# A change to a kernel

A Trainium2 kernel in Tile. Each change is traced through the code before it is run; then its result is given, and at the end why.

## The inputs

From the reference program:

~~~python
D_MODEL = 1024
BATCH = 1
SEQ = 256
DEPTH = 2
GRID_W = 64
CTX_LEN = 256
N_MIXERS = 2
N_HEADS = 16
N_KV_HEADS = 4
HEAD_DIM = D_MODEL // N_HEADS
GROUP = N_HEADS // N_KV_HEADS
Q_DIM = N_HEADS * HEAD_DIM
KV_DIM = N_KV_HEADS * HEAD_DIM
WINDOW = 128
BLOCK = 128
ROPE_THETA = 10000.0
ROPE_QUARTER = HEAD_DIM // 4
CONV_WIDTH = 3
D_FF = 2816
N_MOD = 9
RMS_EPS = 1e-6
NEG_INF = -1e30
HALF_STEP = 0.5
kernel_name = 'hybrid_shortconv_swa_macaron_dit'
_drawn_inputs = setup_inputs
def setup_inputs(seed: int = 0) -> dict:
    key = jax.random.key(seed)
    ks = jax.random.split(key, 16)
    n_conv = (DEPTH + 1) // N_MIXERS
    n_attn = DEPTH // N_MIXERS
    def w(k, shape, fan_in, gain=1.0):
        return gain * fan_in ** -0.5 * jax.random.normal(k, shape, jnp.float32)
    return {
        'x': jax.random.normal(ks[0], (BATCH, SEQ, D_MODEL), jnp.float32),
        'c': jax.random.normal(ks[1], (BATCH, D_MODEL), jnp.float32),
        'ctx': jax.random.normal(ks[2], (BATCH, CTX_LEN, D_MODEL), jnp.float32),
        'c_ctx': jax.random.normal(ks[3], (D_MODEL,), jnp.float32),
        'w_mod': w(ks[4], (DEPTH, D_MODEL, N_MOD * D_MODEL), D_MODEL, 0.5),
        'b_mod': 0.02 * jax.random.normal(ks[5], (DEPTH, N_MOD * D_MODEL), jnp.float32),
        'norm_g': 1.0 + 0.05 * jax.random.normal(ks[6], (DEPTH, 6, D_MODEL), jnp.float32),
        'ffn_w_gu': w(ks[7], (DEPTH, 2, D_MODEL, 2 * D_FF), D_MODEL),
        'ffn_w_down': w(ks[8], (DEPTH, 2, D_FF, D_MODEL), D_FF),
        'conv_w_in': w(ks[9], (n_conv, D_MODEL, 3 * D_MODEL), D_MODEL),
        'conv_w': w(ks[10], (n_conv, CONV_WIDTH, D_MODEL), CONV_WIDTH),
        'conv_w_out': w(ks[11], (n_conv, D_MODEL, D_MODEL), D_MODEL),
        'attn_w_qkv': w(ks[12], (n_attn, D_MODEL, Q_DIM + 2 * KV_DIM), D_MODEL),
        'attn_w_o': w(ks[13], (n_attn, Q_DIM, D_MODEL), Q_DIM),
        'attn_sink': 0.5 * jax.random.normal(ks[14], (n_attn, N_HEADS), jnp.float32),
    }
def setup_inputs(seed=0):
    import zlib
    import numpy as np
    out = dict(_drawn_inputs(seed))
    spreads = {}
    factors = {'attn_sink': 8.0}
    for name, (base, spread) in spreads.items():
        noise = np.random.default_rng([zlib.crc32(name.encode()), seed]).standard_normal(out[name].shape)
        drawn = base * np.exp(spread * noise) if base else spread * noise
        out[name] = __import__('jax').numpy.asarray(drawn.astype(out[name].dtype))
    for name, factor in factors.items():
        out[name] = (out[name] * factor).astype(out[name].dtype)
    return out
~~~

## The kernel

This version passes the check below.

~~~python
from contextlib import ExitStack
import numpy as np
import concourse.bass as bass
import concourse.bacc as bacc
import concourse.tile as tile
from concourse import mybir
from concourse.bass_utils import run_bass_kernel_spmd
from concourse.masks import make_identity
F32 = mybir.dt.float32
F32R = mybir.dt.float32r
BF16 = mybir.dt.bfloat16
AF = mybir.ActivationFunctionType
ALU = mybir.AluOpType
AX = mybir.AxisListType
P = 128
D = 1024
KT = D // P
S = 256
N = 2 * S
DFF = 2816
FT = DFF // P
CHUNKS = ((0, 8), (8, 15), (15, 22))
HQ, HKV, HD = 16, 4, 64
GRID_W = 64
EPS = 1e-6
SLOT = 8
RING = 8
RAW = 3
HEAD = 4
AT = (2.3, 3.6, 14.5, 15.7)
X = slice(0, S)
Z = slice(S, N)
ALL = slice(0, N)
MODS = [(0, 1, 1), (0, 0, 1), (0, 2, 1), (0, 4, 1), (0, 3, 1), (0, 5, 1), (0, 7, 1), (0, 6, 1), (0, 8, 1),
        (1, 1, 1), (1, 0, 1), (1, 2, 1), (1, 4, 1), (1, 3, 1), (1, 5, 0), (1, 7, 0), (1, 6, 0), (1, 8, 0)]
def q_perm():
    heads = []
    for t in range(8):
        p, j = divmod(t, 4)
        heads += [8 * p + j, 8 * p + 4 + j]
    return np.concatenate([np.arange(h * HD, (h + 1) * HD) for h in heads])
def tiles_of(w):
    k, m = w.shape
    return w.reshape(k // P, P, m // P, P).transpose(2, 0, 1, 3)
def slots_of(seq):
    n = seq.shape[0]
    return seq.reshape(n // SLOT, SLOT, P, P).transpose(0, 2, 1, 3).reshape(n // SLOT, P, SLOT * P)
def ffn_slots(w_gu, w_down):
    gu = tiles_of(w_gu)
    dn = tiles_of(w_down)
    out = []
    for a, b in CHUNKS:
        out.append(slots_of(np.stack([gu[a:b], gu[FT + a:FT + b]], 1).reshape(-1, P, P)))
        out.append(slots_of(dn[:, a:b].reshape(-1, P, P)))
    return out
def lay_out(i):
    f = np.float32
    w = []
    w += ffn_slots(i["ffn_w_gu"][0, 0], i["ffn_w_down"][0, 0])
    ci = tiles_of(i["conv_w_in"][0]).reshape(3, 8, KT, P, P)
    w.append(slots_of(ci[[1, 2, 0]].transpose(1, 0, 2, 3, 4).reshape(-1, P, P)))
    w.append(slots_of(tiles_of(i["conv_w_out"][0]).reshape(-1, P, P)))
    w += ffn_slots(i["ffn_w_gu"][0, 1], i["ffn_w_down"][0, 1])
    w += ffn_slots(i["ffn_w_gu"][1, 0], i["ffn_w_down"][1, 0])
    qkv = i["attn_w_qkv"][0]
    pm = q_perm()
    w.append(slots_of(tiles_of(np.concatenate([qkv[:, pm], qkv[:, D:D + 256]], 1)).reshape(-1, P, P)))
    v = qkv[:, D + 256:].reshape(2, 4, P, 256).transpose(0, 2, 1, 3).reshape(2, P, 1024)
    w.append(v)
    w.append(slots_of(tiles_of(i["attn_w_o"][0][pm]).reshape(-1, P, P)))
    w += ffn_slots(i["ffn_w_gu"][1, 1], i["ffn_w_down"][1, 1])
    wst = np.concatenate(w, 0)
    wm = i["w_mod"].reshape(2, D, 9, D).transpose(0, 2, 3, 1)
    wm = np.stack([wm[l, c] for l, c, _ in MODS]).reshape(len(MODS), KT, P, D)
    wm[0] = wm[0].reshape(D, D).T.reshape(KT, P, D)
    bm = i["b_mod"].reshape(2, 9, KT, P)
    bm = np.stack([bm[l, c] for l, c, _ in MODS]).transpose(2, 0, 1)
    ng = i["norm_g"].reshape(12, KT, P).transpose(2, 0, 1)
    cw = i["conv_w"][0].reshape(3, KT, P).transpose(2, 0, 1)
    xz = np.concatenate([i["x"][0], i["ctx"][0]], 0).reshape(N, KT, P).transpose(2, 1, 0)
    d = np.arange(HD)
    axis, half, quar = d // 32, (d // 16) % 2, d % 16
    tok = np.arange(S)
    inv = f(10000.0) ** (-(np.arange(16, dtype=f)) / f(16))
    pos = np.stack([(tok // GRID_W).astype(f), (tok % GRID_W).astype(f)])
    ang = pos[axis] * inv[quar][:, None]
    cos = np.tile(np.cos(ang), (2, 1)).astype(f)
    sin = np.tile(np.sin(ang), (2, 1)).astype(f)
    rot = np.zeros((P, P), f)
    for o in range(P):
        if half[o % HD] == 0:
            rot[o + 16, o] = -1.0
        else:
            rot[o - 16, o] = 1.0
    a = np.arange(P)
    m0 = np.where(a[None, :] <= a[:, None], 0.0, -1e30).astype(f)
    m1 = np.where(a[:, None] <= a[None, :], 0.0, -1e30).astype(f)
    cst = np.concatenate([cos, sin, cos * f(HD ** -0.5), sin * f(HD ** -0.5), rot, m0, m1], 1)
    cc = np.stack([i["c"].reshape(D), i["c_ctx"].reshape(D)])
    cp = cc.reshape(2, KT, P).transpose(2, 1, 0)
    vec = np.concatenate([cp.reshape(P, -1), bm.reshape(P, -1), ng.reshape(P, -1), cw.reshape(P, -1)], 1)
    arrays = dict(xz=xz, wst=wst, wmd=wm.reshape(-1, P, D), vec=vec, cst=cst, cc=cc.reshape(1, 2 * D),
                  snk=i["attn_sink"].reshape(1, HQ))
    return {k: np.ascontiguousarray(a) for k, a in arrays.items()}
class Kernel:
    def __init__(self, ctx, tc, a):
        self.tc, self.nc, self.a = tc, tc.nc, a
        nc = self.nc
        ent = ctx.enter_context
        self.cp = ent(tc.tile_pool(name="cp", bufs=1))
        self.ring = ent(tc.tile_pool(name="ring", bufs=RING))
        self.wk = ent(tc.tile_pool(name="wk", bufs=2))
        self.ps = ent(tc.tile_pool(name="ps", bufs=4, space=bass.MemoryType.PSUM))
        self.st = ent(tc.tile_pool(name="st", bufs=2, space=bass.MemoryType.PSUM))
        self.ut = ent(tc.tile_pool(name="ut", bufs=2, space=bass.MemoryType.PSUM))
        self.slot_at = 0
        self.slots = {}
        self.mod_at = 0
        self.mods = {}
        self.mod_due = None
        self.all_raw = 1 << 30
        cp = self.cp
        crow = []
        for v in range(2):
            t = self.ring.tile([1, D], F32, name="crow", tag="wmd", bufs=2)
            nc.sync.dma_start(out=t, in_=a["cc"][:, v * D:(v + 1) * D])
            crow.append(t)
        nvec = a["vec"].shape[1]
        self.vec = cp.tile([P, nvec], F32, name="vec")
        nc.sync.dma_start(out=self.vec, in_=a["vec"])
        n0 = 2 * KT
        nb = n0 + len(MODS) * KT
        self.bm = lambda m: self.vec[:, n0 + m * KT:n0 + (m + 1) * KT]
        self.g = lambda l, j: self.vec[:, nb + (6 * l + j) * KT:nb + (6 * l + j + 1) * KT]
        self.cw = lambda j, m: self.vec[:, nb + 96 + j * KT + m:nb + 96 + j * KT + m + 1]
        self.xra = cp.tile([P, KT, N], F32, name="xr")
        self.xr = [self.xra[:, k] for k in range(KT)]
        nc.sync.dma_start(out=self.xra[:, :, X], in_=a["xz"][:, :, X])
        self.ones = cp.tile([P, P], F32, name="ones")
        nc.gpsimd.memset(self.ones, 1.0)
        self.mean = cp.tile([P, 1], F32, name="mean")
        nc.gpsimd.memset(self.mean, 1.0 / D)
        self.mhalf = cp.tile([P, 2], F32, name="mhalf")
        nc.gpsimd.memset(self.mhalf, -0.5)
        self.ident = cp.tile([P, P], F32, name="ident")
        make_identity(nc, self.ident)
        self.sp = cp.tile([P, KT, 2], F32, name="sp")
        nc.scalar.activation(self.sp.rearrange("p k v -> p (k v)"), self.vec[:, 0:n0], AF.Silu)
        self.sc = [cp.tile([P, D], F32, name=f"sc{v}", tag=f"sc{v}") for v in range(2)]
        self.crow = crow
    def silu_rows(self, v):
        nc = self.nc
        for q in range(2):
            b = self.bank()
            nc.tensor.matmul(b, self.ones[0:1, :], self.crow[v][:, q * 512:(q + 1) * 512], start=True, stop=True)
            nc.scalar.activation(self.sc[v][:, q * 512:(q + 1) * 512], b, AF.Silu)
    def load(self):
        nc, s = self.nc, self.slot_at
        spare = s >= self.all_raw and s % 5 > 2
        self.slot_at += 1
        raw = self.ring.tile([P, SLOT * P], F32, name="raw", **(dict(tag="wmd", bufs=2) if spare else dict(tag="raw", bufs=RAW)))
        sub = nc.gpsimd if s < 4 else nc.vector
        nc.sync.dma_start(out=raw, in_=self.a["wst"][s])
        hi = self.ring.tile([P, SLOT * P], F32R, name="whi", tag="whi")
        lo = self.ring.tile([P, SLOT * P], F32R, name="wlo", tag="wlo")
        nc.scalar.activation(hi, raw, AF.Copy)
        sub.tensor_tensor(lo, raw, hi.bitcast(F32), ALU.subtract)
        return hi, lo
    def wtile(self, base, i):
        s, j = divmod(i, SLOT)
        s += base
        if s not in self.slots:
            assert s == self.slot_at, (s, self.slot_at)
            self.slots = {q: v for q, v in self.slots.items() if q > s - 12}
            self.slots[s] = self.load()
        hi, lo = self.slots[s]
        return hi[:, j * P:(j + 1) * P], lo[:, j * P:(j + 1) * P]
    def mod_fetch(self):
        m, j = divmod(self.mod_at, KT)
        self.mod_at += 1
        wt = self.ring.tile([P, D], F32, name="wmd", tag="wmd", bufs=2)
        self.nc.sync.dma_start(out=wt, in_=self.a["wmd"][m * KT + j])
        self.mod_due = (m, j, wt)
    def mod_step(self, last=False):
        nc = self.nc
        due = self.mod_due
        self.mod_due = None
        if not last:
            self.mod_fetch()
        if due is None:
            return
        m, j, wt = due
        l, c, both = MODS[m]
        if j == 0:
            self.mods[l, c] = [self.cp.tile([P, KT], F32, name=f"mod{l}_{c}_{v}") for v in range(1 + both)]
        for v in range(1 + both):
            self.dot(wt, v, self.bm(m)[:, j:j + 1], self.mods[l, c][v][:, j:j + 1])
        if j == KT - 1:
            for v in range(1 + both):
                t = self.mods[l, c][v]
                if c % 3 == 1:
                    nc.vector.scalar_tensor_tensor(t, t, 1.0, self.g(l, c // 3 * 2), ALU.add, ALU.mult)
                elif c % 3 == 2:
                    nc.vector.scalar_tensor_tensor(t, t, 1.0 if c == 5 else 0.5, self.g(l, c // 3 * 2 + 1),
                                                   ALU.mult, ALU.mult)
    def dot(self, wt, v, b, out):
        junk = self.wk.tile([P, D], BF16, name="junk", tag="junk", bufs=1)
        self.keep(self.nc.vector.tensor_tensor_reduce(junk, wt, self.sc[v], 1.0, b, ALU.mult, ALU.add, out))
    def keep(self, inst):
        self.tc.stamp_issue_order_token(inst.ins, "kept")
    def mods_until(self, n):
        while self.mod_at < n * KT:
            self.mod_step()
        if self.mod_due is not None:
            self.mod_step(True)
    def rms_of(self, parts):
        nc = self.nc
        prb = self.st.tile([P, 512], F32, name="prb", tag="st")
        pst = prb[:, S:S + 2]
        last = len(parts) - 1
        for t in range(2):
            for i, q in enumerate(parts):
                nc.tensor.matmul(pst[:, t:t + 1], q[:, t * P:(t + 1) * P], self.mean, start=i == 0, stop=i == last)
        ms = self.wk.tile([P, 2], F32, name="ms", tag="ms")
        nc.vector.tensor_scalar(ms, pst, EPS, None, ALU.add)
        r = self.wk.tile([P, 2], F32, name="rr", tag="rr")
        nc.gpsimd.tensor_tensor(r, ms, self.mhalf, ALU.pow)
        return prb, r
    def spread(self, prb, r):
        for t in range(2):
            self.nc.tensor.matmul(prb[:, t * P:(t + 1) * P], r[:, t:t + 1].to_broadcast([P, P]), self.ident,
                                  start=True, stop=True)
        return prb[:, :S]
    def half_bank(self):
        return self.ut.tile([P, 512], F32, name="ut", tag="ut")[:, :S]
    def new_h(self):
        self.h = [(self.cp.tile([P, N], F32R, name=f"hh{k}", tag=f"hh{k}"),
                   self.cp.tile([P, N], F32R, name=f"hl{k}", tag=f"hl{k}")) for k in range(KT)]
    def norms(self, v, y, parts, nxt, fold):
        nc = self.nc
        sl = (X, Z)[v]
        pr = self.rms_of(parts)
        yield
        r = self.spread(*pr)
        rb = r.rearrange("p (a s) -> p a s", a=1).to_broadcast([P, 2, S])
        for k in range(0, KT, 2):
            u = self.ut.tile([P, 512], F32, name="ut", tag="ut").rearrange("p (a s) -> p a s", a=2)
            xk = self.xra[:, k:k + 2, sl]
            nc.vector.tensor_mul(u, y[:, k:k + 2, sl], rb)
            nc.vector.tensor_add(xk, xk, u)
            if nxt is None:
                nc.sync.dma_start(out=self.a["out"][k:k + 2].rearrange("k p s -> p k s"), in_=xk)
                continue
            if k == 0:
                acc = sq = self.wk.tile([P, 2, S], F32, name="acc", tag="junk", bufs=1)
            else:
                sq = self.wk.tile([P, 2, S], F32, name="sq", tag="sq")
            nc.scalar.activation(sq, xk, AF.Square)
            if 0 < k < KT - 2:
                nc.gpsimd.tensor_tensor(acc, acc, sq, ALU.add)
        if nxt is None:
            return
        if fold:
            nc.vector.tensor_add(acc, acc, sq)
            nc.vector.tensor_add(acc[:, 0], acc[:, 0], acc[:, 1])
            parts = [acc[:, 0]]
        else:
            parts = [acc[:, 0], acc[:, 1], sq[:, 0], sq[:, 1]]
        yield
        pr = self.rms_of(parts)
        yield
        l, j = nxt
        a, sh = self.mods[l, 3 * j + 1][v], self.mods[l, 3 * j][v]
        r = self.spread(*pr)
        for k in range(KT):
            t = self.half_bank()
            hi, lo = self.h[k]
            nc.vector.scalar_tensor_tensor(t, self.xr[k][:, sl], a[:, k:k + 1], r, ALU.mult, ALU.mult)
            nc.scalar.activation(hi[:, sl], t, AF.Identity, bias=sh[:, k:k + 1])
            nc.vector.scalar_tensor_tensor(lo[:, sl], t, sh[:, k:k + 1], hi[:, sl].bitcast(F32), ALU.add,
                                           ALU.subtract)
    @staticmethod
    def weave(works, chain=None, at=()):
        at, t = list(at), 0.0
        for w in works:
            for us in w:
                t += us
                while at and t >= at[0]:
                    at.pop(0)
                    next(chain, None)
        for _ in chain or ():
            pass
    def groups(self, jobs, sl, rhs, base):
        nc = self.nc
        n = sl.stop - sl.start
        last = len(rhs) - 1
        for i, (rhi, rlo) in enumerate(rhs):
            for pt, w in jobs:
                whi, wlo = self.wtile(base, w + i)
                nc.tensor.matmul(pt[:, :n], whi, rhi[:, sl], start=i == 0, stop=False)
                nc.tensor.matmul(pt[:, :n], wlo, rhi[:, sl], start=False, stop=False)
                nc.tensor.matmul(pt[:, :n], whi, rlo[:, sl], start=False, stop=i == last)
            yield 3 * len(jobs) * n / 2350
    def bank(self):
        return self.ps.tile([P, 512], F32, name="mm", tag="mm")
    def hilo(self, pair, sl, src, sub=None, keep=False):
        hi, lo = pair
        self.nc.scalar.activation(hi[:, sl], src, AF.Copy)
        i = (sub or self.nc.vector).tensor_tensor(lo[:, sl], src, hi[:, sl].bitcast(F32), ALU.subtract)
        if keep:
            self.keep(i)
    def new_act(self, n):
        return [(self.cp.tile([P, N], F32R, name=f"ah{k}", tag=f"ah{k}"),
                 self.cp.tile([P, N], F32R, name=f"al{k}", tag=f"al{k}")) for k in range(n)]
    def new_y(self):
        return self.cp.tile([P, KT, N], F32, name="y", tag="y")
    def gate_up(self, sl, base, ms, act):
        nc = self.nc
        n = sl.stop - sl.start
        banks = [self.bank() for _ in range(2 * len(ms))]
        tiles = [(2 * m + q) * KT for m in ms for q in range(2)]
        if len(ms) == 1 and sl is ALL:
            for b, w in zip(banks, tiles):
                yield from self.groups([(b, w)], sl, self.h, base)
        else:
            for w in tiles:
                self.wtile(base, w)
            yield from self.groups(list(zip(banks, tiles)), sl, self.h, base)
        for i, m in enumerate(ms):
            pg, pu = banks[2 * i:2 * i + 2]
            sg = self.wk.tile([P, N], F32, name="sg", tag="tmp", bufs=3)
            nc.scalar.activation(sg[:, :n], pg[:, :n], AF.Silu)
            pr = self.wk.tile([P, N], F32, name="pr", tag="tmp", bufs=3)
            self.keep(nc.vector.tensor_mul(pr[:, :n], pu[:, :n], sg[:, :n]))
            self.hilo(act[m], sl, pr[:, :n], keep=True)
    def project(self, sl, base, m, nk, act, y, part, fin=None, fold=True):
        nc = self.nc
        n = sl.stop - sl.start
        p = self.bank()
        assert len(act) == nk
        yield from self.groups([(p, m * nk)], sl, act, base)
        ym = y[:, m, sl]
        if part in ("first", "only"):
            nc.scalar.activation(ym, p[:, :n], AF.Copy)
        else:
            self.keep(nc.vector.tensor_add(ym, ym, p[:, :n]))
        if part in ("last", "only"):
            parts, coef = fin
            if m == 0:
                parts.append(self.wk.tile([P, S], F32, name="accy", tag="accy0" if sl is X else "accy1", bufs=1))
                sq = parts[0]
            else:
                sq = self.wk.tile([P, S], F32, name="sqy", tag="sqy")
            nc.scalar.activation(sq, ym, AF.Square)
            if m == KT - 1 and not fold:
                parts.append(sq)
            elif m > 0:
                nc.gpsimd.tensor_tensor(parts[0], parts[0], sq, ALU.add)
            nc.scalar.activation(ym, ym, AF.Copy, scale=coef[:, m:m + 1])
    def tail(self, l, j, xz, base, nk, act, y, part, nxt):
        coef = self.mods[l, 3 * j + 2]
        parts = [[], []]
        if nxt is not None:
            self.new_h()
        works = [[self.project(sl, base, m, nk, act, y, part, (parts[v], coef[v]), xz) for m in range(KT)]
                 for v, sl in enumerate((X, Z)[:1 + xz])]
        self.weave(works[0])
        x = self.norms(0, y, parts[0], nxt, xz)
        if not xz:
            for _ in x:
                pass
            return None
        self.weave(works[1], x, AT)
        return self.norms(1, y, parts[1], nxt, True)
    def pacer(self, nmods, njobs):
        todo = nmods * KT - self.mod_at
        state = [0, 0]
        def pace(weight=1):
            state[0] += weight
            while state[1] < min(todo, -(-todo * state[0] // njobs)):
                self.mod_step()
                state[1] += 1
        return pace
    def ffn(self, l, j, xz, nxt, nmods, pending):
        first = l == 0 and j == 0
        base = 0 if first else self.slot_at
        y = self.new_y()
        full = ALL if xz else X
        pace = self.pacer(nmods, 2 * (22 - (2 if first else HEAD)) + 16)
        for ci, (a, b) in enumerate(CHUNKS):
            nk = b - a
            act = self.new_act(nk)
            m0 = 0
            if ci == 0:
                if first:
                    m0 = 2
                    self.weave([self.gate_up(ALL, base, range(m0), act)])
                elif xz:
                    m0 = HEAD
                    self.weave([self.gate_up(X, base, [m], act) for m in range(m0)], pending, AT)
                    self.weave([self.gate_up(Z, base, [m], act) for m in range(m0)])
            for m in range(m0, nk):
                self.weave([self.gate_up(full, base, [m], act)])
                pace(2)
            base += 2 * nk
            part = ("first", "mid", "last")[ci]
            if ci < 2:
                for m in range(KT):
                    self.weave([self.project(full, base, m, nk, act, y, part)])
                    pace()
            else:
                self.mods_until(nmods)
                rest = self.tail(l, j, xz, base, nk, act, y, part, nxt)
            base += nk
        return rest
    def conv(self, l, nxt, nmods, pending):
        nc = self.nc
        base = self.slot_at
        act = self.new_act(KT)
        y = self.new_y()
        pace = self.pacer(nmods, KT - 2)
        def mix(sl, m, cg, u, b):
            n = sl.stop - sl.start
            hs = slice(sl.start // S, sl.stop // S)
            nh = n // S
            cs = self.wk.tile([P, N], F32, name="sg", tag="tmp", bufs=3)
            nc.scalar.activation(cs[:, :n], cg[:, :n], AF.Copy)
            cu = self.wk.tile([P, 2, S + 2], F32, name="cu", tag="sq")
            nc.gpsimd.memset(cu[:, hs, 0:1], 0.0)
            nc.gpsimd.memset(cu[:, hs, S + 1:S + 2], 0.0)
            v3 = lambda t: t[:, :n].rearrange("p (h s) -> p h s", h=nh)
            nc.vector.tensor_mul(cu[:, hs, 1:S + 1], v3(u), v3(cs))
            t = self.wk.tile([P, N], F32, name="pr", tag="tmp", bufs=3)
            nc.scalar.activation(v3(t), cu[:, hs, 0:S], AF.Identity, scale=self.cw(0, m))
            nc.vector.scalar_tensor_tensor(v3(t), cu[:, hs, 1:S + 1], self.cw(1, m), v3(t), ALU.mult, ALU.add)
            nc.vector.scalar_tensor_tensor(v3(t), cu[:, hs, 2:S + 2], self.cw(2, m), v3(t), ALU.mult, ALU.add)
            nc.vector.tensor_mul(t[:, :n], b[:, :n], t[:, :n])
            self.hilo(act[m], sl, t[:, :n])
        def channel(sl, m):
            ps = [self.bank() for _ in range(3)]
            jobs = [(p, (3 * m + q) * KT) for q, p in enumerate(ps)]
            if sl is ALL:
                for q in jobs:
                    yield from self.groups([q], sl, self.h, base)
            else:
                for _, w in jobs:
                    self.wtile(base, w)
                yield from self.groups(jobs, sl, self.h, base)
            mix(sl, m, *ps)
        m0 = 2
        self.weave([channel(X, m) for m in range(m0)], pending, AT)
        self.weave([channel(Z, m) for m in range(m0)])
        for m in range(m0, KT):
            self.weave([channel(ALL, m)])
            pace()
        base += 3 * KT
        self.mods_until(nmods)
        return self.tail(l, 1, True, base, KT, act, y, "only", nxt)
    def attention(self, l, nxt, nmods, pending):
        nc, cp, wk = self.nc, self.cp, self.wk
        base = self.slot_at
        act = [(cp.tile([P, N], F32R, name=f"ah{k}", tag=f"ah{k}"),
                cp.tile([P, N], F32R, name=f"al{k}", tag=f"al{k}")) for k in range(KT)]
        rt = self.ring.tile([P, 4, S], F32, name="rtab", tag="raw", bufs=RAW)
        nc.sync.dma_start(out=rt, in_=self.a["cst"][:, :4 * S].rearrange("p (a s) -> p a s", a=4))
        rtab = [rt[:, 0:2], rt[:, 2:4]]
        msk = wk.tile([P, 3 * P], F32, name="msk", tag="junk", bufs=1)
        nc.scalar.dma_start(out=msk, in_=self.a["cst"][:, 4 * S:])
        rot = wk.tile([P, P], F32R, name="rot", tag="tmp", bufs=3)
        nc.scalar.activation(rot, msk[:, 0:P], AF.Copy)
        mib = wk.tile([P, 3 * P], BF16, name="mib", tag="tmp", bufs=3)
        mkb, idb = mib[:, :2 * P], mib[:, 2 * P:]
        nc.vector.tensor_copy(mkb, msk[:, P:])
        nc.vector.tensor_copy(idb, self.ident)
        snk = cp.tile([P, HQ], F32, name="snk")
        nc.scalar.dma_start(out=snk, in_=self.a["snk"].partition_broadcast(P))
        kt = []
        for i in range(2):
            t = cp.tile([P, 2, N], F32R, name="kt", tag=f"sc{i}")
            kt.append((t[:, 0], t[:, 1]))
        def rope(p, pair, tab):
            rh = wk.tile([P, S], F32R, name="rh", tag="sqy")
            rl = wk.tile([P, S], F32R, name="rl", tag="accy0", bufs=1)
            self.hilo((rh, rl), X, p[:, X])
            t1 = wk.tile([P, S], F32, name="t1", tag="sq")
            nc.scalar.activation(t1, p[:, X], AF.Copy)
            nc.gpsimd.tensor_tensor(t1, t1, tab[:, 0], ALU.mult)
            yield
            pr = self.bank()
            nc.tensor.matmul(pr[:, X], rot, rh, start=True, stop=False)
            nc.tensor.matmul(pr[:, X], rot, rl, start=False, stop=True)
            t2 = wk.tile([P, S], F32, name="t2", tag="sq")
            nc.vector.tensor_mul(t2, pr[:, X], tab[:, 1])
            nc.gpsimd.tensor_tensor(t1, t1, t2, ALU.add)
            self.hilo(pair, X, t1)
        self.all_raw = base
        turning = []
        def query(t):
            p = self.bank()
            for i, us in enumerate(self.groups([(p, t * KT)], X, self.h, base)):
                if i == 5 and turning:
                    next(turning.pop(), None)
                yield us
            turning.append(rope(p, act[t], rtab[1]))
            next(turning[0])
        def key(i):
            p = self.bank()
            for q, us in enumerate(self.groups([(p, (8 + i) * KT)], ALL, self.h, base)):
                if q == 3 and turning:
                    next(turning.pop(), None)
                yield us
            turning.append(rope(p, kt[i], rtab[0]))
            next(turning[0])
            self.hilo(kt[i], Z, p[:, Z])
        self.weave([query(t) for t in range(8)], pending, AT)
        self.weave([key(i) for i in range(2)])
        base += 10
        vt = cp.tile([P, 2, 4, HKV, P], F32R, name="vt", tag="y")
        vv = [[vt[:, i, t] for t in range(4)] for i in range(2)]
        nc.gpsimd.memset(vt.bitcast(F32), 0.0)
        vps = [self.bank() for _ in range(4)]
        for s in range(2):
            for t in range(4):
                if s == 0 and t == 1:
                    next(turning.pop(), None)
                for q in range(4):
                    k = 4 * s + q
                    if base + s not in self.slots:
                        self.slots[base + s] = self.load()
                    wh, wl = (w[:, q * S:(q + 1) * S] for w in self.slots[base + s])
                    hh, hl = (h[:, t * P:(t + 1) * P] for h in self.h[k])
                    nc.tensor.matmul(vps[t][:, X], hh, wh, start=k == 0, stop=False)
                    nc.tensor.matmul(vps[t][:, X], hl, wh, start=False, stop=False)
                    nc.tensor.matmul(vps[t][:, X], hh, wl, start=False, stop=k == KT - 1)
        base += 2
        for t in range(4):
            src = vps[t][:, X].rearrange("p (g e d) -> p g e d", e=2, d=HD)
            for e in range(2):
                dh = vv[0][t].rearrange("p (g e) c -> p g e c", e=2)[:, :, e, e * HD:(e + 1) * HD]
                dl = vv[1][t].rearrange("p (g e) c -> p g e c", e=2)[:, :, e, e * HD:(e + 1) * HD]
                nc.scalar.activation(dh, src[:, :, e], AF.Copy)
                nc.vector.tensor_tensor(dl, src[:, :, e], dh.bitcast(F32), ALU.subtract)
        units = [(p2, qb, e) for p2 in range(2) for qb in range(2) for e in range(2)]
        soft, turned, pos = {}, {}, {}
        def scores(i):
            p2, qb, e = units[i]
            g = 2 * p2 + e
            rows = slice(e * HD, (e + 1) * HD)
            m4, s4, n4, es, r4 = (wk.tile([P, 4], F32, name=n, tag=n) for n in ("m4", "s4", "n4", "es", "r4"))
            pe = []
            kh, kl = (w[rows, :] for w in kt[p2])
            for j in range(4):
                qh, ql = (w[rows, qb * P:(qb + 1) * P] for w in act[4 * p2 + j])
                sp = self.bank()
                nc.tensor.matmul(sp, qh, kh, start=True, stop=False)
                nc.tensor.matmul(sp, qh, kl, start=False, stop=False)
                nc.tensor.matmul(sp[:, (1 - qb) * P:(2 - qb) * P], idb, mkb[:, qb * P:(qb + 1) * P], start=False,
                                 stop=False)
                nc.tensor.matmul(sp, ql, kh, start=False, stop=True)
                h = 4 * g + j
                nc.vector.tensor_reduce(m4[:, j:j + 1], sp, AX.X, ALU.max)
                nc.vector.tensor_scalar(n4[:, j:j + 1], m4[:, j:j + 1], snk[:, h:h + 1], -1.0, ALU.max, ALU.mult)
                e_ = cp.tile([P, 512], F32, name="pe", tag=f"hh{(4 * i + j) % 8}")
                nc.scalar.activation(e_, sp, AF.Exp, bias=n4[:, j:j + 1], accum_out=s4[:, j:j + 1])
                pe.append(e_)
            nc.vector.tensor_add(es, snk[:, 4 * g:4 * g + 4], n4)
            nc.scalar.activation(es, es, AF.Exp)
            nc.vector.tensor_add(s4, s4, es)
            nc.vector.reciprocal(r4, s4)
            dg = cp.tile([P, 4, P], F32, name="dg4", tag=f"hl{6 + i % 2}")
            for j in range(4):
                nc.gpsimd.tensor_scalar(dg[:, j], self.ident, r4[:, j:j + 1], None, ALU.mult)
            soft[i] = pe, dg
        def turn(i):
            pe, dg = soft.pop(i)
            turned[i] = []
            for kc in range(4):
                tp = self.ut.tile([P, 512], F32, name="tp", tag="ut")
                for j in range(4):
                    nc.tensor.matmul(tp[:, j * P:(j + 1) * P], pe[j][:, kc * P:(kc + 1) * P], dg[:, j], start=True,
                                     stop=True)
                q = 2 * ((4 * i + kc) % 3)
                th = cp.tile([P, 512], F32R, name="th", tag=f"hl{q}")
                tl = cp.tile([P, 512], F32R, name="tl", tag=f"hl{q + 1}")
                self.hilo((th, tl), ALL, tp)
                turned[i].append((th, tl))
        def values(i):
            p2, qb, e = units[i]
            g = 2 * p2 + e
            if e == 0:
                pos[i // 2] = self.st.tile([P, 512], F32, name="po", tag="st")
            po = pos[i // 2]
            for kc, (th, tl) in enumerate(turned.pop(i)):
                nc.tensor.matmul(po, vv[0][kc][:, g], th, start=e == 0 and kc == 0, stop=False)
                nc.tensor.matmul(po, vv[1][kc][:, g], th, start=False, stop=False)
                nc.tensor.matmul(po, vv[0][kc][:, g], tl, start=False, stop=e == 1 and kc == 3)
            if e == 1:
                for j in range(4):
                    osl = slice(S + qb * P, S + (qb + 1) * P)
                    self.hilo(act[4 * p2 + j], osl, po[:, j * P:(j + 1) * P])
        scores(0)
        for i in range(len(units)):
            if i + 1 < len(units):
                scores(i + 1)
            if i > 0:
                values(i - 1)
            turn(i)
        values(len(units) - 1)
        self.mods_until(nmods)
        y = self.new_y()
        oact = [(hi[:, S:], lo[:, S:]) for hi, lo in act]
        self.tail(l, 1, False, base, KT, oact, y, "only", nxt)
    def start(self):
        nc = self.nc
        xn = self.new_y()
        b1 = self.cp.tile([P, KT, 1], F32, name="b1")
        nc.vector.tensor_scalar(b1[:, :, 0], self.bm(0), 1.0, None, ALU.add)
        sca = self.cp.tile([P, KT, 2], F32, name="sca")
        shi = self.cp.tile([P, KT, 2], F32, name="shi")
        for c, t in ((1, sca), (0, shi)):
            self.mods[0, c] = [t[:, :, v] for v in range(2)]
        self.new_h()
        def fetch(c, k, tag, bufs):
            wt = self.ring.tile([P, D], F32, name="wmd", tag=tag, bufs=bufs)
            nc.sync.dma_start(out=wt, in_=self.a["wmd"][c * KT + k])
            return wt
        scale = [fetch(0, k, "whi", RING) for k in range(KT)]
        shift = [fetch(1, 0, "wlo", RING)]
        nc.sync.dma_start(out=self.xra[:, :, Z], in_=self.a["xz"][:, :, Z])
        shift.append(fetch(1, 1, "wlo", RING))
        for i in range(2):
            shift.append(fetch(1, 2 + i, "wlo", RING))
            for q in range(2):
                self.wtile(0, (2 * i + q) * SLOT)
        for i in range(2):
            shift.append(fetch(1, 4 + i, "wmd", 2))
        for i in range(2):
            shift.append(fetch(1, 6 + i, "raw", RAW))
        def stats(v):
            h = (X, Z)[v]
            sq = [self.cp.tile([P, 2, S], F32, name="sq0", tag=f"a{'hl'[v]}{i}") for i in range(4)]
            for i in range(4):
                nc.scalar.activation(sq[i], self.xra[:, 2 * i:2 * i + 2, h], AF.Square)
            for i, q in ((0, 1), (2, 3), (0, 2)):
                nc.vector.tensor_add(sq[i], sq[i], sq[q])
            pr = self.rms_of([sq[0][:, 0], sq[0][:, 1]])
            yield
            r = self.spread(*pr)
            rb = r.rearrange("p (a s) -> p a s", a=1).to_broadcast([P, 2, S])
            for k in range(0, KT, 2):
                nc.vector.tensor_mul(xn[:, k:k + 2, h], self.xra[:, k:k + 2, h], rb)
            yield
        ps = [self.bank() for _ in range(2)]
        sx, sz = stats(0), stats(1)
        for k in range(KT):
            for q in range(2):
                nc.tensor.matmul(ps[q][0:2, :], self.sp[:, k], scale[k][:, q * 512:(q + 1) * 512], start=k == 0,
                                 stop=k == KT - 1)
            if k in (2, 4):
                next(sx)
            if k in (1, 3):
                self.silu_rows(k // 2)
        pt = self.st.tile([P, 512], F32, name="pt", tag="st")
        next(sz)
        for q in range(2):
            row = self.wk.tile([2, N], F32, name="row", tag="sq")
            nc.scalar.activation(row, ps[q][0:2, :], AF.Copy)
            for j in range(4):
                c = 8 * q + 2 * j
                nc.tensor.matmul(pt[:, c:c + 2], row[:, j * P:(j + 1) * P], self.ident[0:2, 0:2], start=True, stop=True)
        nc.vector.tensor_add(sca, pt[:, 0:16].rearrange("p (k v) -> p k v", v=2), b1.to_broadcast([P, KT, 2]))
        g = self.g(0, 0).rearrange("p (k o) -> p k o", o=1)
        nc.vector.tensor_mul(sca, sca, g.to_broadcast([P, KT, 2]))
        next(sz)
        for k in range(KT):
            for v in range(2):
                self.dot(shift[k], v, self.bm(1)[:, k:k + 1], shi[:, k, v:v + 1])
            t = self.wk.tile([P, N], F32, name="sq", tag="sq")
            for v, h in enumerate((X, Z)):
                nc.scalar.activation(t[:, h], xn[:, k, h], AF.Identity, scale=sca[:, k, v:v + 1],
                                     bias=shi[:, k, v:v + 1])
            self.hilo(self.h[k], ALL, t, nc.gpsimd)
        self.mod_at = 2 * KT
    def build(self):
        self.start()
        p = self.ffn(0, 0, True, (0, 1), 8, None)
        p = self.conv(0, (0, 2), 8, p)
        p = self.ffn(0, 2, True, (1, 0), 14, p)
        p = self.ffn(1, 0, True, (1, 1), 18, p)
        self.attention(1, (1, 2), 18, p)
        self.ffn(1, 2, False, None, 18, None)
        assert self.slot_at == self.a["wst"].shape[0], self.slot_at
        assert self.mod_at == len(MODS) * KT
def build(nc, shapes):
    a = {n: nc.dram_tensor("in_" + n, s, F32, kind="ExternalInput").ap() for n, s in shapes.items()}
    a["out"] = nc.dram_tensor("out_y", (KT, P, S), F32, kind="ExternalOutput").ap()
    with tile.TileContext(nc, schedule_with_timeline_sim=True) as tc, ExitStack() as ctx:
        ctx.enter_context(tc.manual_schedule(engines={mybir.EngineType.PE}))
        Kernel(ctx, tc, a).build()
def kernel(**inputs):
    arrays = lay_out({k: np.asarray(v) for k, v in inputs.items()})
    nc = bacc.Bacc("TRN2", target_bir_lowering=False, num_devices=1)
    build(nc, {n: v.shape for n, v in arrays.items()})
    r = run_bass_kernel_spmd(nc, [{"in_" + n: v for n, v in arrays.items()}], core_ids=[0])
    y = r.results[0]["out_y"]
    return np.ascontiguousarray(y.reshape(D, S).T).reshape(1, S, D)
~~~

## The check

Each version is built for the chip and then run in the instruction-level simulator with its race detector on. The run must end, and the outputs must be finite and agree with the reference within bounds. A version can fail by a data race, a semaphore race, a deadlock, NaN or inf, wrong values, a read of memory that it has not written, or a refusal by the build. The simulator fills memory that was never written with NaN and refuses most reads of bytes that still belong to an earlier tile. Tile gives a tile its slot at its first write; tiles of one tag take their slots in the order in which the code first writes them, while other ready work may be reordered; a deadlock over slots is found when the kernel is built.

## Change 1, to the kernel above

~~~diff
--- before.py
+++ after.py
@@ -64,9 +64,9 @@
     w += ffn_slots(i["ffn_w_gu"][1, 0], i["ffn_w_down"][1, 0])
     qkv = i["attn_w_qkv"][0]
     pm = q_perm()
-    w.append(slots_of(tiles_of(np.concatenate([qkv[:, pm], qkv[:, D:D + 256]], 1)).reshape(-1, P, P)))
+    q = slots_of(tiles_of(qkv[:, pm]).reshape(-1, P, P))
     v = qkv[:, D + 256:].reshape(2, 4, P, 256).transpose(0, 2, 1, 3).reshape(2, P, 1024)
-    w.append(v)
+    w += [q[:6], slots_of(tiles_of(qkv[:, D:D + 256]).reshape(-1, P, P)), v, q[6:]]
     w.append(slots_of(tiles_of(i["attn_w_o"][0][pm]).reshape(-1, P, P)))
     w += ffn_slots(i["ffn_w_gu"][1, 1], i["ffn_w_down"][1, 1])
     wst = np.concatenate(w, 0)
@@ -156,7 +156,7 @@
             nc.scalar.activation(self.sc[v][:, q * 512:(q + 1) * 512], b, AF.Silu)
     def load(self):
         nc, s = self.nc, self.slot_at
-        spare = s >= self.all_raw and s % 5 > 2
+        spare = s >= self.all_raw and s % 5 > 2 and not self.no_wmd[0] <= s < self.no_wmd[1]
         self.slot_at += 1
         raw = self.ring.tile([P, SLOT * P], F32, name="raw", **(dict(tag="wmd", bufs=2) if spare else dict(tag="raw", bufs=RAW)))
         sub = nc.gpsimd if s < 4 else nc.vector
@@ -478,51 +478,59 @@
         for i in range(2):
             t = cp.tile([P, 2, N], F32R, name="kt", tag=f"sc{i}")
             kt.append((t[:, 0], t[:, 1]))
-        def rope(p, pair, tab):
-            rh = wk.tile([P, S], F32R, name="rh", tag="sqy")
-            rl = wk.tile([P, S], F32R, name="rl", tag="accy0", bufs=1)
+        def rope(p, pair, tab, late=False):
+            rh, rl = (w[:, Z] for w in pair)
             self.hilo((rh, rl), X, p[:, X])
-            t1 = wk.tile([P, S], F32, name="t1", tag="sq")
+            t1 = wk.tile([P, S], F32, name="t1", tag="sqy" if late else "sq")
             nc.scalar.activation(t1, p[:, X], AF.Copy)
             nc.gpsimd.tensor_tensor(t1, t1, tab[:, 0], ALU.mult)
             yield
             pr = self.bank()
             nc.tensor.matmul(pr[:, X], rot, rh, start=True, stop=False)
             nc.tensor.matmul(pr[:, X], rot, rl, start=False, stop=True)
-            t2 = wk.tile([P, S], F32, name="t2", tag="sq")
+            t2 = wk.tile([P, S], F32, name="t2", tag="accy0", bufs=1)
             nc.vector.tensor_mul(t2, pr[:, X], tab[:, 1])
             nc.gpsimd.tensor_tensor(t1, t1, t2, ALU.add)
             self.hilo(pair, X, t1)
         self.all_raw = base
+        self.no_wmd = (base + 12, base + 20)
         turning = []
-        def query(t):
-            p = self.bank()
-            for i, us in enumerate(self.groups([(p, t * KT)], X, self.h, base)):
-                if i == 5 and turning:
-                    next(turning.pop(), None)
+        def project(ts, sl, first, done):
+            banks = [self.bank() for _ in ts]
+            for i in range(len(ts)):
+                self.wtile(base, (first + i) * KT)
+            for i, us in enumerate(self.groups([(b, (first + j) * KT) for j, b in enumerate(banks)], sl, self.h, base)):
+                if i in (3, 5, 7) and turning:
+                    next(turning.pop(0), None)
                 yield us
-            turning.append(rope(p, act[t], rtab[1]))
-            next(turning[0])
-        def key(i):
-            p = self.bank()
-            for q, us in enumerate(self.groups([(p, (8 + i) * KT)], ALL, self.h, base)):
-                if q == 3 and turning:
-                    next(turning.pop(), None)
-                yield us
-            turning.append(rope(p, kt[i], rtab[0]))
-            next(turning[0])
-            self.hilo(kt[i], Z, p[:, Z])
-        self.weave([query(t) for t in range(8)], pending, AT)
-        self.weave([key(i) for i in range(2)])
-        base += 10
+            for t, b in zip(ts, banks):
+                done(t, b)
+        def query(ts, first):
+            def done(t, b):
+                turning.append(rope(b, act[t], rtab[1], t in ts[1:]))
+                next(turning[-1])
+            return project(ts, X, first, done)
+        def keyx(ts, first):
+            def done(t, b):
+                turning.append(rope(b, kt[t], rtab[0]))
+                next(turning[-1])
+            return project(ts, X, first, done)
+        def keyz(ts, first):
+            return project(ts, Z, first, lambda t, b: self.hilo(kt[t], Z, b[:, :S]))
+        self.weave([query((0, 1, 2), 0), query((3,), 3), query((4,), 4), query((5,), 5), keyx((0,), 6), keyx((1,), 7)],
+                   pending, AT)
+        self.weave([keyz((0,), 6), keyz((1,), 7)])
+        while turning:
+            next(turning.pop(0), None)
+        base += 8
         vt = cp.tile([P, 2, 4, HKV, P], F32R, name="vt", tag="y")
         vv = [[vt[:, i, t] for t in range(4)] for i in range(2)]
-        nc.gpsimd.memset(vt.bitcast(F32), 0.0)
+        for e in range(2):
+            z = vt.bitcast(F32).rearrange("p i t (g e) c -> p (i t g) e c", e=2)
+            nc.gpsimd.memset(z[:, :, e, (1 - e) * HD:(2 - e) * HD], 0.0)
         vps = [self.bank() for _ in range(4)]
         for s in range(2):
             for t in range(4):
-                if s == 0 and t == 1:
-                    next(turning.pop(), None)
                 for q in range(4):
                     k = 4 * s + q
                     if base + s not in self.slots:
@@ -536,76 +544,85 @@
         for t in range(4):
             src = vps[t][:, X].rearrange("p (g e d) -> p g e d", e=2, d=HD)
             for e in range(2):
-                dh = vv[0][t].rearrange("p (g e) c -> p g e c", e=2)[:, :, e, e * HD:(e + 1) * HD]
-                dl = vv[1][t].rearrange("p (g e) c -> p g e c", e=2)[:, :, e, e * HD:(e + 1) * HD]
+                dh, dl = (vv[i][t].rearrange("p (g e) c -> p g e c", e=2)[:, :, e, e * HD:(e + 1) * HD] for i in range(2))
                 nc.scalar.activation(dh, src[:, :, e], AF.Copy)
                 nc.vector.tensor_tensor(dl, src[:, :, e], dh.bitcast(F32), ALU.subtract)
-        units = [(p2, qb, e) for p2 in range(2) for qb in range(2) for e in range(2)]
-        soft, turned, pos = {}, {}, {}
+        units = [(p2, qb, jp) for p2 in range(2) for jp in range(2) for qb in range(2)]
+        soft, turned = {}, {}
         def scores(i):
-            p2, qb, e = units[i]
-            g = 2 * p2 + e
-            rows = slice(e * HD, (e + 1) * HD)
+            p2, qb, jp = units[i]
             m4, s4, n4, es, r4 = (wk.tile([P, 4], F32, name=n, tag=n) for n in ("m4", "s4", "n4", "es", "r4"))
-            pe = []
-            kh, kl = (w[rows, :] for w in kt[p2])
-            for j in range(4):
-                qh, ql = (w[rows, qb * P:(qb + 1) * P] for w in act[4 * p2 + j])
-                sp = self.bank()
-                nc.tensor.matmul(sp, qh, kh, start=True, stop=False)
-                nc.tensor.matmul(sp, qh, kl, start=False, stop=False)
-                nc.tensor.matmul(sp[:, (1 - qb) * P:(2 - qb) * P], idb, mkb[:, qb * P:(qb + 1) * P], start=False,
-                                 stop=False)
-                nc.tensor.matmul(sp, ql, kh, start=False, stop=True)
-                h = 4 * g + j
-                nc.vector.tensor_reduce(m4[:, j:j + 1], sp, AX.X, ALU.max)
-                nc.vector.tensor_scalar(n4[:, j:j + 1], m4[:, j:j + 1], snk[:, h:h + 1], -1.0, ALU.max, ALU.mult)
-                e_ = cp.tile([P, 512], F32, name="pe", tag=f"hh{(4 * i + j) % 8}")
-                nc.scalar.activation(e_, sp, AF.Exp, bias=n4[:, j:j + 1], accum_out=s4[:, j:j + 1])
-                pe.append(e_)
-            nc.vector.tensor_add(es, snk[:, 4 * g:4 * g + 4], n4)
+            pe = [None] * 4
+            rows = [slice(e * HD, (e + 1) * HD) for e in range(2)]
+            qs = slice(qb * P, (qb + 1) * P)
+            for jj in range(2):
+                sp = [self.bank() for _ in range(2)]
+                for a, (x, w) in enumerate(((0, 0), (0, 1), (1, 0))):
+                    for e in range(2):
+                        nc.tensor.matmul(sp[e], act[4 * p2 + 2 * jp + jj][x][rows[e], qs], kt[p2][w][rows[e], :],
+                                         start=a == 0, stop=False)
+                for e in range(2):
+                    nc.tensor.matmul(sp[e][:, (1 - qb) * P:(2 - qb) * P], idb, mkb[:, qs], start=False, stop=True)
+                for e in range(2):
+                    c = 2 * e + jj
+                    h = 4 * (2 * p2 + e) + 2 * jp + jj
+                    nc.vector.tensor_reduce(m4[:, c:c + 1], sp[e], AX.X, ALU.max)
+                    nc.vector.tensor_scalar(n4[:, c:c + 1], m4[:, c:c + 1], snk[:, h:h + 1], -1.0, ALU.max, ALU.mult)
+                    if i % 2 == 0:
+                        pe[c] = self.xra[:, 2 * c:2 * c + 2, Z]
+                    else:
+                        pe[c] = cp.tile([P, 2, S], F32, name="pe", tag=f"hh{c}")
+                    nc.scalar.activation(pe[c], sp[e].rearrange("p (a s) -> p a s", a=2), AF.Exp,
+                                         bias=n4[:, c:c + 1], accum_out=s4[:, c:c + 1])
+            sk = snk[:, 8 * p2:8 * p2 + 8].rearrange("p (e j) -> p e j", e=2)[:, :, 2 * jp:2 * jp + 2]
+            nc.vector.tensor_add(es.rearrange("p (e j) -> p e j", e=2), sk, n4.rearrange("p (e j) -> p e j", e=2))
             nc.scalar.activation(es, es, AF.Exp)
             nc.vector.tensor_add(s4, s4, es)
             nc.vector.reciprocal(r4, s4)
-            dg = cp.tile([P, 4, P], F32, name="dg4", tag=f"hl{6 + i % 2}")
-            for j in range(4):
-                nc.gpsimd.tensor_scalar(dg[:, j], self.ident, r4[:, j:j + 1], None, ALU.mult)
+            dg = self.ring.tile([P, 4, P], F32, name="dg4", tag="wmd", bufs=2)
+            for c in range(4):
+                nc.gpsimd.tensor_scalar(dg[:, c], self.ident, r4[:, c:c + 1], None, ALU.mult)
             soft[i] = pe, dg
-        def turn(i):
-            pe, dg = soft.pop(i)
             turned[i] = []
-            for kc in range(4):
-                tp = self.ut.tile([P, 512], F32, name="tp", tag="ut")
-                for j in range(4):
-                    nc.tensor.matmul(tp[:, j * P:(j + 1) * P], pe[j][:, kc * P:(kc + 1) * P], dg[:, j], start=True,
-                                     stop=True)
-                q = 2 * ((4 * i + kc) % 3)
-                th = cp.tile([P, 512], F32R, name="th", tag=f"hl{q}")
-                tl = cp.tile([P, 512], F32R, name="tl", tag=f"hl{q + 1}")
-                self.hilo((th, tl), ALL, tp)
-                turned[i].append((th, tl))
-        def values(i):
-            p2, qb, e = units[i]
-            g = 2 * p2 + e
-            if e == 0:
-                pos[i // 2] = self.st.tile([P, 512], F32, name="po", tag="st")
-            po = pos[i // 2]
-            for kc, (th, tl) in enumerate(turned.pop(i)):
-                nc.tensor.matmul(po, vv[0][kc][:, g], th, start=e == 0 and kc == 0, stop=False)
-                nc.tensor.matmul(po, vv[1][kc][:, g], th, start=False, stop=False)
-                nc.tensor.matmul(po, vv[0][kc][:, g], tl, start=False, stop=e == 1 and kc == 3)
-            if e == 1:
-                for j in range(4):
+        def turn(i, kc):
+            pe, dg = soft[i]
+            tp = self.ut.tile([P, 512], F32, name="tp", tag="ut")
+            for c in range(4):
+                nc.tensor.matmul(tp[:, c * P:(c + 1) * P], pe[c][:, kc // 2, kc % 2 * P:(kc % 2 + 1) * P], dg[:, c], start=True,
+                                 stop=True)
+            q = 2 * kc
+            th = cp.tile([P, 512], F32R, name="th", tag=f"hl{q}")
+            tl = cp.tile([P, 512], F32R, name="tl", tag=f"hl{q + 1}")
+            self.hilo((th, tl), ALL, tp)
+            turned[i].append((th, tl))
+        def values(i, kc):
+            p2, qb, jp = units[i]
+            if kc == 0:
+                po[i] = self.st.tile([P, 512], F32, name="po", tag="st")[:, :S]
+            for a, (x, w) in enumerate(((0, 0), (0, 1), (1, 0))):
+                for e in range(2):
+                    g = 2 * p2 + e
+                    nc.tensor.matmul(po[i], vv[w][kc][:, g], turned[i][kc][x][:, e * S:(e + 1) * S],
+                                     start=(kc, a, e) == (0, 0, 0), stop=(kc, a, e) == (3, 2, 1))
+            if kc == 3:
+                for jj in range(2):
                     osl = slice(S + qb * P, S + (qb + 1) * P)
-                    self.hilo(act[4 * p2 + j], osl, po[:, j * P:(j + 1) * P])
+                    self.hilo(act[4 * p2 + 2 * jp + jj], osl, po[i][:, jj * P:(jj + 1) * P])
+        po = {}
         scores(0)
+        self.weave([query((6,), 0), query((7,), 1)])
+        while turning:
+            next(turning.pop(0), None)
         for i in range(len(units)):
             if i + 1 < len(units):
                 scores(i + 1)
-            if i > 0:
-                values(i - 1)
-            turn(i)
-        values(len(units) - 1)
+            for kc in range(4):
+                if i > 0:
+                    values(i - 1, kc)
+                turn(i, kc)
+        for kc in range(4):
+            values(len(units) - 1, kc)
+        base += 2
         self.mods_until(nmods)
         y = self.new_y()
         oact = [(hi[:, S:], lo[:, S:]) for hi, lo in act]
~~~

### Trace

1. Hunks in order.
- `lay_out`: weight slots become q0–q5, k (2), v (2), q6–q7, then `w_o`.
- `load`: adds `self.no_wmd` to the `spare` test; touches tags `wmd` and `raw`.
- `rope`: scratch `rh`, `rl` move to the Z halves of `pair`; `t1` uses `sq` or `sqy`; `t2` uses `accy0`.
- `project`, `query`, `keyx`, `keyz`: new generators over `mm` banks and ring slots.
- `vt` memset covers only half of each 128-column block.
- `scores`: pairs of banks per `jj`; `pe` in `xra` Z or tags `hh0`–`hh3`; `dg` in `wmd`.
- `turn` and `values` go per `kc`; `po` is 256 columns; queries 6 and 7 run after `scores(0)`.

2. Slot numbers. Each ffn consumes 44+22 = 66 slots and conv 32, so attention starts at 66+32+66+66 = 230. `slots_of(tiles_of(qkv[:, pm]))` gives 64 tiles, 8 slots; the keys give 2 and v 2. Layout: 230–235 are q0–q5, 236–237 k, 238–239 v, 240–241 q6 and q7, 242 on `w_o`. The first trip `query((0, 1, 2), 0)` calls `wtile` for 230, 231, 232. `query((5,), 5)` loads 235, `keyx((1,), 7)` loads 237. `keyz` finds 236 and 237 in `self.slots`. After `base += 8` v loads 238 and 239; the unchanged `base += 2` gives 240, and `query((6,), 0)`, `query((7,), 1)` load 240 and 241. The last `base += 2` gives 242. The assertion in `wtile` holds each time. Generators read `base` lazily, but each weave is exhausted before `base` moves.

3. Is `self.no_wmd` read before it exists? `s >= self.all_raw` is false until `self.all_raw = base`, and `self.no_wmd` is set on the next line with no load between. Range is 242–249, exactly `w_o`.

4. Can `wmd` (2 slots) deadlock with `dg`? Among 230–241, residues 3 and 4 mod 5 are 233, 234, 238, 239. Slots 240 and 241 use `raw`. Modulation fetches ended in the previous ffn, called with 18. So the order is raw 238, 239, dg0, dg1, dg2. Raws free after the split. dg2 belongs to `scores(2)` at i=1, behind `turn(0, 0..3)`, which frees dg0; dg7 at i=6 follows `turn(5, ...)`. No cycle.

5. `rtab` now holds a `raw` slot until `rope` of query 7. Two other `raw` slots remain, and raw 240 and 241 need only their split. Their `whi`/`wlo` slots come from 232 and 233, whose queries finished. No raw waits on the last rope in a way that the rope waits on.

6. Is the Z-half scratch of `rope` live elsewhere? For queries, `act[t]` Z is next written by `values` at `osl`. `act[6]` and `act[7]` are written there only for units with p2=1, jp=1, long after rope 7, which is flushed before the loop. For keys, `kt[0]` Z is rewritten at the end of `keyz((0,))`; its rope finished during `keyx((1,))`. Rope of k1 does its second part at i=3 of `keyz((0,))`, before `keyz((1,))` writes `kt[1]` Z. These are tile accesses, so write-after-read waits are generated.

7. `t1` and `t2`. After the triple, rope 0 holds one `sq`, ropes 1 and 2 hold both `sqy` slots. Does the pending chain compete? Each triple step is 9·256/2350 = 0.98 us, 7.84 in all, so chain stages at 2.3 and 3.6, where `norms` writes its `sq` tiles, are emitted before `done`. Stages at 14.5 and 15.7 use no `sq`. In `query((3,), 3)` ropes 0, 1, 2 advance at i=3, 5, 7, freeing all before rope 3 takes `sq`. `t2` with one slot is freed by the Pool add that follows it.

8. PSUM `mm` (4 banks). The triple uses three, query 3 the fourth; `pr` of rope 0 waits only for reads of bank 0 by ScalarE and VectorE, which await nothing later on TensorE. The v phase takes four, then the two pairs in `scores(0)`; each is released by copies or by reduce and Exp. `tp` keeps two `ut` banks and `po` two `st` banks. No waiting circle is found.

9. Zeroing of `vt`. The view merges i (step 2048), t (512), g (256) into 16 steps of 256, which is uniform. For e=0 columns 64:128 are zeroed, for e=1 columns 0:64; `dh` and `dl` write `e * HD:(e + 1) * HD`. Every byte read by `vv[w][kc][:, g]` is written.

10. Scores banks. For e=0 and e=1 the stationary rows start at 0 and 64, in two row tiles. The Trainium skill forbids different row tiles from accessing one bank at once; here `sp[0]` and `sp[1]` are separate banks, and the mask matmul spans all rows. Products are hi·hi, hi·lo, lo·hi, with `start` only on the first. The mask matmul alone carries `stop=True`, over 128 of 512 columns. The skill's PSUM page states that the last flag acts as 0x0, so the full-bank read after it is sound.

11. Where do the probabilities live? For even i, `self.xra[:, 2 * c:2 * c + 2, Z]`: was the context residual still needed? Its last reader is the pending `norms(1, ...)`, drained by the first weave; `tail(l, 1, False, ...)` and the last ffn touch X only. For odd i, `hh0`–`hh3`: `self.h` is last read by query 7, before `scores(1)`. `scores(3)` reuses them after `turn(1, 3)`. The 3-D Exp output has matching input shape [P, 2, 256], and the accumulator sums along the free elements, all 512.

12. Indices. c = 2e + jj, h = 8·p2 + 4e + 2jp + jj; `sk` picks the same heads in that order. `turn` takes key chunk kc at a = kc//2, offset kc%2·128. Columns e·256 + jj·128 of `th` feed `po` column jj·128, and the `q_perm` tile 4·p2 + 2jp + jj matches `act`. All eight units cover every `act` tile and both `qb`, so `oact` is fully written.

13. `values` accumulates. Only (0, 0, 0) starts; the next matmul with e=1 covers the same 256 columns and adds; vv's zero half keeps the heads apart. Each `po` has its own bank. `turn(i, kc)` rewrites `hl{2kc}` after `values(i - 1, kc)` read it; the first trip follows query 7's reads of `self.h`.

14. Sizes do not grow: `dg` is 2 KiB in a 4 KiB slot, `t1` fits the 1 KiB `sqy` slot, `pe` and `th` are 2 KiB. Two-input VectorE operations have at most one PSUM input, and Pool reads only SBUF.

15. Weighing: no fault was met. The riskiest new access is the Exp into `xra` Z, closed by the weave's `for _ in chain or (): pass`, which puts the last context read earlier. A small doubt remains over the partial-column closing flag. The forecast is a pass.

Verdict before the run: it passes the check (chance of passing: 88 in 100).

### Result

The version passed the check.

## Why change 1 passed

A near version deadlocked:

~~~text
DeadlockException: Deadlock detected!
Tile t1_11327 (needed by I-11328, InstActivation from kernel.py::486) is waiting for a slot of tag 'sq' of pool 'wk' (bufs=2); all of that tag's slots are held by t1_11313, t1_11320.
Tile mm_11377 (needed by I-11378, InstMatmult from kernel.py::490) is waiting for a slot of tag 'mm' (without tag= or offset=, a tile's tag is its name) of pool 'ps' (bufs=4); all of that tag's slots are held by mm_11185, mm_11330, mm_11349, mm_11363.
Tile rl_11386 (needed by I-11388, InstTensorTensor from kernel.py::309) is waiting for a slot of tag 'accy0' of pool 'wk' (bufs=1); all of that tag's slots are held by rl_11324.
[cut]
~~~

From that version to this one (the hunks that bear on the fault; 6 others are left out):

~~~diff
--- before.py
+++ after.py
@@ -479,9 +479,8 @@
             t = cp.tile([P, 2, N], F32R, name="kt", tag=f"sc{i}")
             kt.append((t[:, 0], t[:, 1]))
-        def rope(p, pair, tab):
-            rh = wk.tile([P, S], F32R, name="rh", tag="sqy")
-            rl = wk.tile([P, S], F32R, name="rl", tag="accy0", bufs=1)
+        def rope(p, pair, tab, late=False):
+            rh, rl = (w[:, Z] for w in pair)
             self.hilo((rh, rl), X, p[:, X])
-            t1 = wk.tile([P, S], F32, name="t1", tag="sq")
+            t1 = wk.tile([P, S], F32, name="t1", tag="sqy" if late else "sq")
             nc.scalar.activation(t1, p[:, X], AF.Copy)
             nc.gpsimd.tensor_tensor(t1, t1, tab[:, 0], ALU.mult)
@@ -490,5 +489,5 @@
             nc.tensor.matmul(pr[:, X], rot, rh, start=True, stop=False)
             nc.tensor.matmul(pr[:, X], rot, rl, start=False, stop=True)
-            t2 = wk.tile([P, S], F32, name="t2", tag="sq")
+            t2 = wk.tile([P, S], F32, name="t2", tag="accy0", bufs=1)
             nc.vector.tensor_mul(t2, pr[:, X], tab[:, 1])
             nc.gpsimd.tensor_tensor(t1, t1, t2, ALU.add)
@@ -509,5 +508,5 @@
         def query(ts, first):
             def done(t, b):
-                turning.append(rope(b, act[t], rtab[1]))
+                turning.append(rope(b, act[t], rtab[1], t in ts[1:]))
                 next(turning[-1])
             return project(ts, X, first, done)
~~~

The near version broke on slot order in `rope`. The triple `query((0, 1, 2), 0)` starts three ropes before any is finished; in each, `t1` stays held at least until the later `t2` is added to it.

In the near version `t1` and `t2` both used tag `sq`, which has two slots. `t1_11313` and `t1_11320`, read from the code as ropes 0 and 1, hold both. `t1_11327`, the third, is written next in code order, so rope 0's `t2` queues behind it. Yet `t1_11313` is freed only after `nc.gpsimd.tensor_tensor(t1, t1, t2, ALU.add)`, which needs that `t2`: a cycle. The `mm_11377` and `rl_11386` lines fit as consequences, likely banks waiting for the `t2` multiply and for the third `t1` copy, and the next rope's `rl`.

The rule, that tiles of one tag are first written in code order, comes from the stated check; the message names the tag.

This version breaks the cycle with two moves: `tag="sqy" if late else "sq"` sends ropes 1 and 2 to `sqy`, leaving one `t1` in `sq`, and `t2` moves to `accy0`, where no `t1` queues. That works because `rh, rl = (w[:, Z] for w in pair)` took the rope's own scratch out of both tags. Whether either move alone suffices is not run.

The trace in hindsight. The forecast was right. Step 7 decided it: it places rope 0's `t1` in `sq`, the others in both `sqy` slots, and has each `t2` freed by its Pool add. It does not spell out that a shared tag would put `t2` behind the third `t1`. Recounted: 66 and 32 slots, base 230, w_o at 242–249, 0.98 us per step and 7.84 in all. Step 15 ranks the Exp into `xra` above the slot order, though the near run broke on the slots. The pass settles, for the checker, the doubt over the closing flag on part of the columns; for the chip it rests on the PSUM page, where that flag acts as 0x0.

To carry over. When a change starts several generators before finishing any, list per tag the tiles each holds at its pause and those it needs after; a later-needed tile sharing the held tile's tag queues behind every earlier-written one and can close a cycle.
